# A change to a kernel

A Trainium2 kernel in Tile for eight cores. Each change is traced through the code before it is run; then its result is given, and at the end why.

## The inputs

From the reference program:

~~~python
D_MODEL = 1024
BATCH = 1
SEQ = 512
DEPTH = 2
GRID_W = 64
CTX_LEN = 256
N_EVEN = (DEPTH + 1) // 2
N_ODD = DEPTH // 2
LAST_EVEN = (DEPTH - 1) - (DEPTH - 1) % 2
EPS = 1e-6
N_MOD = 9
D_FF = 2816
A_HEADS = D_MODEL // 256
A_HEAD_DIM = 64
A_V_DIM = 2 * A_HEAD_DIM
A_WIDTH = A_HEADS * A_V_DIM
Q_BLOCK = 128
ROPE_BASE = 10000.0
ROPE_FREQS = A_HEAD_DIM // 4
B_GROUPS = D_MODEL // 256
B_GROUP_CH = 128
B_WIDTH = B_GROUPS * B_GROUP_CH
B_CHUNK = 128
Q_COLS = A_HEADS * 2 * A_HEAD_DIM
K_COLS = A_HEADS * 2 * A_HEAD_DIM
V_COLS = A_HEADS * A_V_DIM
Z_COLS = 2 * B_WIDTH
IN_COLS = Q_COLS + K_COLS + V_COLS + Z_COLS
MIX_WIDTH = A_WIDTH + B_WIDTH
C_GROUPS = 4
C_GROUP_CH = D_MODEL // C_GROUPS
kernel_name = "hybrid_diffattn_gmlp_fnet_macaron_dit"
_first_inputs = setup_float32
_narrow_inputs = setup_float32
~~~

The reference program's inputs, by name, type and shape, before any split over the cores:

~~~text
x: bfloat16 [1, 512, 1024]
c: bfloat16 [1, 1024]
ctx: bfloat16 [1, 256, 1024]
c_ctx: bfloat16 [1024]
ada_w: bfloat16 [2, 1024, 9216]
ada_b: bfloat16 [2, 9216]
ffn_w_gu: bfloat16 [2, 2, 1024, 5632]
ffn_w_down: bfloat16 [2, 2, 2816, 1024]
mix_w_in: bfloat16 [1, 1024, 2560]
mix_w_out: bfloat16 [1, 1024, 1024]
diff_lambda: bfloat16 [1, 4, 64]
diff_subln_g: bfloat16 [1, 128]
sgu_norm_g: bfloat16 [1, 4, 128]
sgu_norm_b: bfloat16 [1, 4, 128]
sgu_w: bfloat16 [1, 4, 128, 128]
sgu_b: bfloat16 [1, 4, 128]
fourier_w_out: bfloat16 [1, 1024, 1024]
fourier_b_out: bfloat16 [1, 1024]
final_norm_g: bfloat16 [1024]
~~~

## The kernel

This version passes the check below. Parts that the changes do not touch are left out, as marked.

~~~python
import math
import ml_dtypes
import numpy as np
import concourse.bass as bass
from concourse import mybir
BF = mybir.dt.bfloat16
F32 = mybir.dt.float32
I32 = mybir.dt.int32
ALU = mybir.AluOpType
ACT = mybir.ActivationFunctionType
AX = mybir.AxisListType
ET = mybir.EngineType
GROUPS = [list(range(8))]
EPS = 1e-6
EK, EA, EB = 27, 1.5078125 / 8192, 1.6484375 / 8192
assert abs(EK * EA * EB / EPS - 1) < 1e-5
KT = 8
HID = 352
W = 16
LAM_INIT = 0.8 - 0.6 * math.exp(0.0)
GELU_A = 0.044715
GELU_C = math.sqrt(2.0 / math.pi)
def input_shard_spec():
    ab = ("core_a", "core_b")
    return {
        "sgu_w": (None, ab, None, None),
        "sgu_norm_g": (None, ab, None),
        "sgu_norm_b": (None, ab, None),
        "sgu_b": (None, ab, None),
    }
def _own_rows(r):
    return np.array([c * 128 + r * 16 + i for c in range(4) for i in range(16)])
# ... lines 33 to 47 left out
def _perm():
    p = np.zeros((128, 128), np.float32)
    for m in range(128):
        if (m % 32) < 16:
            p[m + 16, m] = -1.0
        else:
            p[m - 16, m] = 1.0
    return p
# ... lines 56 to 72 left out
def kernel(tc, ins, outs):
# ... lines 74 to 94 left out
    ):
        def psum(shape, dt=F32):
            return psp.tile(shape, dt, name="b", tag="b")
        def plong(shape, dt=F32):
            return plp.tile(shape, dt, name="h", tag="h")
        def after(ld, trig):
            if trig is not None:
                tc.add_manual_dep(
                    ld.ins, trig.ins.name,
                    mybir.DependencyInfo(mybir.DependencyClass.Sync, mybir.DependencyReason.DATA),
                    reason="pace",
                )
            return ld
        def warm(n):
            ps = psum([128, 512])
            for i in range(n):
                pe.matmul(ps[:].rearrange("p (a b) -> p a b", a=4), ones_ms[:], ones_ms[:].unsqueeze(1).to_broadcast([128, 4, 128]), start=(i == 0), stop=(i == n - 1))
        def bc(ap, w):
            return ap.unsqueeze(2).to_broadcast([ap.shape[0], ap.shape[1], w])
        def xpair(name):
            return xch.tile([128, 2, 8, 128], BF, name=name, tag="x4k", bufs=12)
        def xbufs(name, n):
            ps = [xpair(f"{name}{i}") for i in range(n // 2)]
            return [ps[i // 2][:, i % 2] for i in range(n)]
        ident = cst.tile([128, 128], BF, name="ident")
        pool.dma_start(out=ident[:], in_=ident_d[:, :])
        cvec = cst.tile([16, 128], BF, name="cvec")
# ... lines 122 to 126 left out
        xrow = cst.tile([128, 1024], BF, name="xrow", tag="t2")
# ... lines 128 to 130 left out
        crow = cst.tile([32, 1024], BF, name="crow", tag="paT0")
        sync.dma_start(out=crow[:], in_=csrc[:, bass.ds(pid * 16, 16), :])
        ada0 = wts.tile([128, 8, 1152], BF, name="ada0", tag="ada")
        a0f = ada0[:].rearrange("p a b -> p (a b)")
        def ada_load(l, col, n, name, wt, trig=None, parts=1, eng=sync, pid=pid):
            bt = cst.tile([1, n], BF, name=name + "b")
            src = ins["ada_w"][l, :, bass.ds(pid * n + col, n)].rearrange("(t p) n -> p t n", p=128)
            for q in range(len(trig) if isinstance(trig, list) else parts):
                sl = slice(q * 8 // parts, (q + 1) * 8 // parts)
                tr = trig[q] if isinstance(trig, list) else trig
                after(eng.dma_start(out=wt[:, sl, :], in_=src[:, sl, :]), tr)
            after(eng.dma_start(out=bt[:], in_=ins["ada_b"][l:l + 1, bass.ds(pid * n + col, n)]), trig[0] if isinstance(trig, list) else trig)
            return wt, bt
        adaA = ada_load(0, 0, 256, "adaA", a0f[:, 0:2048].rearrange("p (a b) -> p a b", a=8), eng=act, pid=apid)
        def ffn_tiles():
            return (wff.tile([128, 8, 2, HID], BF, name="gu"), wff.tile([128, 3, 1024], BF, name="dn"))
        def load_gu(wt, l, f, hf, trig=None, lo=0, hi=8):
            after(sync.dma_start(
                out=wt[0][:, lo:hi, hf, :],
                in_=ins["ffn_w_gu"][l, f, lo * 128:hi * 128, bass.ds(pid * HID + hf * 2816, HID)].rearrange("(t p) n -> p t n", p=128)), trig)
        def load_dn(wt, l, f, trig=None):
            wd = ins["ffn_w_down"][l, f, bass.ds(pid * HID, HID), :]
            after(sync.dma_start(out=wt[1][:, 0:2, :], in_=wd[0:256, :].rearrange("(t p) n -> p t n", p=128)), trig)
            after(sync.dma_start(out=wt[1][0:96, 2, :], in_=wd[256:352, :]), trig)
# ... lines 155 to 157 left out
        ones_ms = cst.tile([128, 128], BF, name="ones_ms")
        pool.memset(ones_ms[:], 1.0 / 1024)
        lamv = cst.tile([128, 2, 2], F32, name="lamv")
        pool.memset(lamv[:], 1.0)
        dmy = cst.tile([128, 2], F32, name="dmy")
        ones2 = cst.tile([128, 2], F32, name="ones2")
        pool.memset(ones2[:], 1.0)
        epst = cst.tile([128, 1], F32, name="epst")
        pool.memset(epst[:], EPS * 9.0 / 64.0)
        def table(func):
            act.activation(out=dmy[:], in_=ones2[:], func=func)
        ones_r = cst.tile([1, 128], BF, name="ones_r")
        pool.memset(ones_r[:], 1.0)
        epsr = cst.tile([EK, 128], BF, name="epsr")
        pool.memset(epsr[:], EA)
        epsw = cst.tile([EK, 32], BF, name="epsw")
        pool.memset(epsw[:], EB)
        def square(xv, w):
            sq = wk.tile([128, 8, w], BF, name=f"sq{w}")
            act.activation(out=sq[:], in_=xv, func=ACT.Square)
            return sq
        def mean_sq(sq, w, eps=True):
            ps = psum([128, w])
            for k in range(KT):
                pe.matmul(ps[:], ones_ms[:], sq[:, k, :], start=(k == 0), stop=(not eps and k == KT - 1))
            if eps:
                pe.matmul(ps[:], epsr[:], epsw[:, 0:w], start=False, stop=True)
            return ps
        def mean_wide(sq):
            ps = psum([128, KT, W])
            pe.matmul(ps[:], ones_ms[:], sq[:], start=True, stop=False, skip_group_check=True)
            pe.matmul(ps[:, 0, :], epsr[:], epsw[:, 0:W], start=False, stop=True, skip_group_check=True)
            v = wk.tile([128, W], F32, name="ms")
            dve.tensor_reduce(out=v[:], in_=ps[:].rearrange("p k w -> p w k"), axis=AX.X, op=ALU.add)
            return v
        def weave(*gens):
            gens = list(gens)
            while gens:
                for g in list(gens):
                    if next(g, gens) is gens:
                        gens.remove(g)
        def rsqrt83_g(v, shape):
            n = shape[1]
            y = wk.tile(shape, F32, name=f"rs_y{n}")
            t = wk.tile(shape, F32, name=f"rs_t{n}")
# ... lines 203 to 212 left out
            return y
        def rsqrt83(v, shape):
            out = []
            def run():
                out.append((yield from rsqrt83_g(v, shape)))
            weave(run())
            return out[0]
        def root83(v, shape, bias):
            s = wk.tile(shape, F32, name=f"rs_t{shape[1]}")
            y = wk.tile(shape, F32, name=f"rs_y{shape[1]}")
            act.activation(out=s[:], in_=v, func=ACT.Sqrt, scale=9.0 / 64.0, bias=bias)
            dve.reciprocal(out=y[:], in_=s[:])
            return y
        class Norm:
            def __init__(self, xv, w, sc, sh, outv):
                self.xv, self.w, self.sc, self.sh, self.outv = xv, w, sc, sh, outv
                self.fast = self.wide = False
            def scale(self):
                self.xs = wk.tile([128, 8, self.w], F32, name=f"xs{self.w}")
                dve.tensor_tensor(out=self.xs[:], in0=self.xv, in1=bc(self.sc, self.w), op=ALU.mult)
            def square(self):
                self.sq = square(self.xv, self.w)
            def finish_g(self):
                w = self.w
                if self.fast:
                    y = root83(mean_sq(self.sq, w, False)[:], [128, w], epst[:, 0:1])
                else:
                    y = yield from rsqrt83_g((mean_wide(self.sq) if self.wide else mean_sq(self.sq, w))[:], [128, w])
                yb = y[:].unsqueeze(1).to_broadcast([128, 8, w])
                yield
                if self.sh is None:
                    dve.tensor_tensor(out=self.outv, in0=self.xs[:], in1=yb, op=ALU.mult)
                else:
                    dve.tensor_tensor(out=self.xs[:], in0=self.xs[:], in1=yb, op=ALU.mult)
                    yield
                    dve.tensor_tensor(out=self.outv, in0=self.xs[:], in1=bc(self.sh, w), op=ALU.add)
            def finish(self):
                weave(self.finish_g())
        def prep(src, add, mul, name):
            t = cst.tile([128, 8], F32, name=name)
            dve.tensor_scalar(out=t[:], in0=src, scalar1=mul, scalar2=add, op0=ALU.mult, op1=ALU.add)
            return t[:]
        R38 = 3.0 / 8.0
        scale1 = lambda src, name: prep(src, R38, R38, name)
        class Block:
            def __init__(self, cc):
                self.cc, self.i = cc, 0
            def send(self, dst, src, **k):
                cc = self.cc
                sem = cc.sems[self.i]
                self.i += 1
                inc = cc.remote_dma_broadcast_einops(dst, src, remote_sem=sem, **k)
                cc.wait_inc(sem, inc, acquire=[dst])
                return cc.last_trigger
            def gather(self, dst, src, pat="R p f -> S p R f", **sizes):
                return self.send(dst, src, repeat=pat, sizes=sizes or None)
            def a2a(self, dst, src):
                return self.send(dst, src, rearrange="R p S f -> S p R f")
        def ada_mm(wb, ntile, nv, name, later=False):
            wt, bt = wb
            mine = cst.tile([128, ntile, nv], F32, name=f"mine{name}")
            ps = (plong if later else psum)([128, ntile, nv])
            def part(t):
                for k in range(KT):
                    pe.matmul(ps[:, t, :], wt[:, k, t * 128:(t + 1) * 128], scT[:, 0:nv, k], start=(k == 0), stop=False, skip_group_check=True)
                pe.matmul(ps[:, t, :], bt[0:1, t * 128:(t + 1) * 128], ones_r[0:1, 0:nv], start=False, stop=True, skip_group_check=True)
# ... lines 279 to 283 left out
            def copy():
                dve.tensor_copy(out=mine[:], in_=ps[:])
                return mine
            return copy()
        def ada(blk, wb, ntile, nv, name, ev):
            mine = ada_mm(wb, ntile, nv, name)
            t = blk.gather(ev[:], mine[:].rearrange("p a b -> p (a b)"))
            return ev[:].rearrange("p r (t v) -> p (r t) v", v=nv), t
        xT = cst.tile([128, 8, 64], F32, name="xT")
        cT = cst.tile([128, 8, 32], F32, name="cT")
        xcol = lambda c: xT[:, :, c * W:(c + 1) * W]
        acts = {}
        sent = {}
        def up(key, wt, evf, hts, later=False):
            gu = wt[0]
            if key not in acts:
                acts[key] = wk.tile([128, 3, 128], BF, name="actT", bufs=3)
            a = acts[key]
            fin = []
            for ht in hts:
                m = 128 if ht < 2 else 96
                ps = psum([128, 2, 128])
                for hf in range(2):
                    for k in range(KT):
                        pe.matmul(ps[0:m, hf, :].rearrange("p (r w) -> p r w", w=W), gu[:, k, hf, ht * 128:ht * 128 + m], evf(k),
                                  start=(k == 0), stop=(k == KT - 1))
                def evac(ht=ht, m=m, ps=ps):
                    s = wk.tile([128, 128], BF, name="sil", bufs=3)
                    act.activation(out=s[0:m, :], in_=ps[0:m, 0, :], func=ACT.Silu)
                    dve.tensor_tensor(out=a[0:m, ht, :], in0=s[0:m, :], in1=ps[0:m, 1, :], op=ALU.mult)
                if later:
                    fin.append(evac)
                else:
                    evac()
            return fin
        class Down:
            def __init__(self, blk, key, wt, rcv):
                self.blk, self.dn, self.a, self.rcv = blk, wt[1], acts.pop(key), rcv
                self.snd = wk.tile([128, 8, 8, W], BF, name="snd", bufs=2)
            def half(self, b):
                ps = psum([128, 4, 128])
                for j in range(4):
                    mt = b * 4 + j
                    for t in range(3):
                        kk = 128 if t < 2 else 96
                        pe.matmul(ps[:, j, :], self.dn[0:kk, t, mt * 128:(mt + 1) * 128], self.a[0:kk, t, :], start=(t == 0), stop=(t == 2))
                act.activation(out=self.snd[:, :, b * 4:b * 4 + 4, :], in_=ps[:].rearrange("p j (s w) -> p s j w", w=W), func=ACT.Copy)
            def part(self, b, mid=None):
                snd = self.snd[:, b * 4:b * 4 + 4].rearrange("p a c w -> p (a c w)")
                ps = psum([128, 4, 128])
                for t in range(3):
                    if t == 2 and mid:
                        mid()
                    for j in range(4):
                        mt = b * 4 + j
                        kk = 128 if t < 2 else 96
                        pe.matmul(ps[:, j, :], self.dn[0:kk, t, mt * 128:(mt + 1) * 128], self.a[0:kk, t, :], start=(t == 0 and j == 0),
                                  stop=(t == 2 and j == 3), skip_group_check=True)
                act.activation(out=snd.rearrange("p (s k w) -> p s k w", s=8, k=4), in_=ps[:].rearrange("p j (s w) -> p s j w", w=W), func=ACT.Copy)
                dst = self.rcv.rearrange("p r f -> p (r f)")[:, b * 512:(b + 1) * 512].rearrange("p (r f) -> p r f", r=8)
                return self.blk.a2a(dst, snd.rearrange("p (s f) -> p s f", s=8))
            def send(self):
                return self.blk.a2a(self.rcv, self.snd[:].rearrange("p s k w -> p s (k w)"))
        class Post:
            def __init__(self, rcv, xv, gate, sc, sh, ship, on_pe=False, wide=None):
                self.rcv, self.xv, self.gate, self.ship, self.on_pe = rcv, xv, gate, ship, on_pe
                self.hh = wk.tile([128, 8, W], BF, name="hh", bufs=3)
                self.norm = Norm(xv, W, sc, sh, self.hh[:])
                self.norm.wide = not on_pe if wide is None else wide
            def a_g(self):
                t = wk.tile([128, 8, W], F32, name="red")
                if self.on_pe:
                    ps = psum([128, 128])
                    for r in range(8):
                        pe.matmul(ps[:], ident[:], self.rcv[:, r, :], start=(r == 0), stop=(r == 7))
                    src = ps
                else:
                    src = wk.tile([128, 128], F32, name="redr")
                    dve.tensor_reduce(out=src[:], in_=self.rcv.rearrange("p r f -> p f r"), axis=AX.X, op=ALU.add)
                    yield
                dve.tensor_tensor(out=t[:], in0=src[:].rearrange("p (k w) -> p k w", w=W), in1=bc(self.gate, W), op=ALU.mult)
                yield
                dve.tensor_tensor(out=self.xv, in0=self.xv, in1=t[:], op=ALU.add)
                yield
                self.norm.scale()
            def a(self):
                weave(self.a_g())
            def b(self):
                self.norm.square()
            def c(self):
                self.norm.finish()
                return self.ship(self.hh)
            def all(self):
                self.a()
                self.b()
                return self.c()
        class PostRow(Post):
            def __init__(self, rcv, xv, gate, sc, shrow, ship, on_pe=False, fast=False):
                super().__init__(rcv, xv, gate, sc, None, ship, on_pe)
                self.shrow, self.fast = shrow, fast
                self.norm.scale = self.scale
            def half_g(self, b):
                ks = slice(4 * b, 4 * b + 4)
                src = self.rcv.rearrange("p r f -> p (r f)")[:, b * 512:(b + 1) * 512].rearrange("p (r f) -> p r f", r=8)
                ps = psum([128, 4, W])
                for r in range(8):
                    pe.matmul(ps[:], ident[:], src[:, r, :], start=(r == 0), stop=(r == 7))
                t = wk.tile([128, 4, W], F32, name="redh")
                xv = self.xv[:, ks, :]
                dve.tensor_tensor(out=t[:], in0=ps[:], in1=bc(self.gate[:, ks], W), op=ALU.mult)
                yield
                dve.tensor_tensor(out=xv, in0=xv, in1=t[:], op=ALU.add)
                if b == 0:
                    self.norm.sq = wk.tile([128, 8, W], BF, name=f"sq{W}")
                act.activation(out=self.norm.sq[:, ks, :], in_=xv, func=ACT.Square)
                yield
                dve.tensor_tensor(out=self.hh[:, ks, :], in0=xv, in1=bc(self.norm.sc[:, ks], W), op=ALU.mult)
            def scale(self):
                dve.tensor_tensor(out=self.hh[:], in0=self.xv, in1=bc(self.norm.sc, W), op=ALU.mult)
            def b(self):
                self.norm.square()
            def turn(self):
                self.ps = psum([128, 128], BF)
                pe.transpose(self.ps[:], self.hh[:].rearrange("p k w -> p (k w)"), ident[:])
            def mean_a(self):
                self.part = psum([128, 1])
                pe.matmul(self.part[:], self.norm.sq[:].rearrange("p k w -> p (k w)"), ones_ms[:, 0:1], start=True, stop=True)
            def mean_b(self):
                self.cp = wk.tile([128, 1], BF, name="cp")
                dve.tensor_copy(out=self.cp[:], in_=self.part[:])
            def mean_c(self):
                self.ms = psum([128, 1])
                pe.matmul(self.ms[:], samew, self.cp[:], start=True, stop=self.fast)
                if not self.fast:
                    pe.matmul(self.ms[:], epsr[:], epsw[:, 0:1], start=False, stop=True)
            def c(self):
                y = root83(self.ms[:], [128, 1], epst[:, 0:1]) if self.fast else rsqrt83(self.ms[:], [128, 1])
                hr = wk.tile([128, 128], BF, name="hr")
                if self.shrow is None:
                    dve.tensor_scalar(out=hr[:], in0=self.ps[:], scalar1=y[:, 0:1], scalar2=None, op0=ALU.mult)
                else:
                    dve.scalar_tensor_tensor(out=hr[:], in0=self.ps[:], scalar=y[:, 0:1], in1=self.shrow[:], op0=ALU.mult, op1=ALU.add)
                return self.ship(hr)
        def shipper(blk, dst):
            return lambda hh: blk.gather(dst, hh[:].rearrange("p k w -> p (k w)"))
        def tail(p, q, fill=lambda n: None):
            h0, h1 = q.half_g(0), q.half_g(1)
            next(h0)
            fin = p.norm.finish_g()
            for g in (fin, h0, fin, h1, h0, fin, h1, fin, h1, fin):
                next(g, None)
            fill(0)
            q.turn()
            q.mean_a()
            next(fin, None)
            q.mean_b()
            next(fin, None)
            p.ship(p.hh)
            q.mean_c()
            fill(1)
            return q.c()
        pend = []
        def step(key, wt, rhs, dn=None, post=None, defer=False):
            t = None
            up(key, wt, rhs, [0])
            p = pend.pop() if pend else None
            if p:
                p.norm.finish()
            if dn:
                dn.half(0)
            if post:
                post.a()
            if dn:
                dn.half(1)
                t = dn.send()
            up(key, wt, rhs, [1])
            if p:
                sent[key - 1] = p.ship(p.hh)
            if post:
                post.b()
            up(key, wt, rhs, [2])
            if post and defer:
                pend.append(post)
            elif post:
                sent[key] = post.c()
            return t
        evA = xch.tile([128, 8, 4], F32, name="evA")
        evB1 = xch.tile([128, 8, 6], F32, name="evB1")
# ... lines 472 to 476 left out
        with tc.collective(replica_groups=GROUPS, shared_outs=outsA, sems=18, stream="a") as cc:
            A = Block(cc)
            scv = cst.tile([16, 128], BF, name="scv")
# ... lines 480 to 489 left out
            scT = cst.tile([128, 2, 8], BF, name="scT")
            dve.tensor_copy(out=scT[:].rearrange("p a b -> p (a b)"), in_=pt[:])
            xn0 = cst.tile([128, 2, 8, W], BF, name="xn0")
# ... lines 493 to 510 left out
            shx = cst.tile([128, 8], F32, name="shx")
            dve.tensor_copy(out=shx[:], in_=sh_x)
            sc_c = scale1(mA[:, 8:16, 1], "sc1c")
            evmt = cst.tile([128, 2, 8, 8, W], BF, name="evm", tag="t4")
            evm = [evmt[:, c] for c in range(2)]
            def mod0(c):
                for k in range(KT):
                    o, i = evm[c][:, :, k, :], ej0[:, c, :, k, :]
                    if k % 3 == 1:
                        act.activation(out=o, in_=i, func=ACT.Identity, scale=sc_x[:, k:k + 1], bias=shx[:, k:k + 1])
                    else:
                        dve.tensor_scalar(out=o, in0=i, scalar1=sc_x[:, k:k + 1], scalar2=shx[:, k:k + 1], op0=ALU.mult, op1=ALU.add)
            nj = []
            for j, (xv, sc, sh) in enumerate([(xT[:, :, 32:64], sc_x, sh_x), (cT[:], sc_c, sh_c)]):
                hj = cst.tile([128, 8, 32], BF, name=f"hj{j}")
                nj.append((Norm(xv, 32, sc, sh, hj[:]), hj))
            def send_j(j, fin=None):
                weave(fin or nj[j][0].finish_g())
                return A.gather(ej[j + 1].rearrange("p r k w -> p r (k w)"), nj[j][1][:].rearrange("p k w -> p (k w)"))
            def rhs1(n):
                if n < 2:
                    return lambda k: evm[n][:, :, k, :]
                return lambda k: ej[n // 2][:, :, k, (n % 2) * W:(n % 2 + 1) * W]
            views1 = [xcol(c) for c in range(4)] + [cT[:, :, 0:W], cT[:, :, W:2 * W]]
            mods = {}
            def post1(n):
                sfx = "x" if n < 4 else "c"
                dst = hev[n // 2][:, n % 2].rearrange("p r k w -> p r (k w)")
                return Post(rcv1[n], views1[n], mods["g1" + sfx], mods["sc2" + sfx], mods["sh2" + sfx], shipper(A, dst), n >= 4)
            w_in = wts.tile([128, 8, 5, 128], BF, name="w_in", tag="win")
            w_out = wts.tile([128, 8, 1024], BF, name="w_out", tag="wo")
            ropek = cst.tile([128, 2, 512], BF, name="ropek")
            ropeq = cst.tile([128, 2, 256], BF, name="ropeq")
            perm = cst.tile([128, 128], BF, name="perm")
            lamt = cst.tile([128, 4, 64], BF, name="lamt")
            sublng = cst.tile([128, 1], BF, name="sublng")
            sgug = cst.tile([128, 1], BF, name="sgug")
            sgubB = cst.tile([128, 128], BF, name="sgubB")
            sgubs = cst.tile([1, 128], BF, name="sgubs")
            sguw = cst.tile([128, 128], BF, name="sguw")
            ffn2 = ffn_tiles()
            def load_win(j, trig):
                after(sync.dma_start(out=w_in[:, :, j, :], in_=ins["mix_w_in"][0, :, bass.ds(head * 128 + j * 512, 128)].rearrange("(t p) n -> p t n", p=128)), trig)
            def load_wout(q, trig):
                after(sync.dma_start(out=w_out[:, q * 2:q * 2 + 2, :], in_=ins["mix_w_out"][0, q * 256:(q + 1) * 256, :].rearrange("(t p) n -> p t n", p=128)), trig)
            qT = cst.tile([128, 256], BF, name="qT")
            kT = cst.tile([128, 768], BF, name="kT")
            vrow = cst.tile([128, 6, 128], BF, name="vrow")
            gT = cst.tile([128, 2, 2, 128], BF, name="gT")
            def pair(k, j):
                return hev[j][:, :, :, k, :]
            def qrhs(k, j):
                return hev[j][:, bass.ds(half, 1), :, k, :]
            def proj(j, rhs, out):
                for k in range(KT):
                    pe.matmul(out, w_in[:, k, j, :], rhs(k), start=(k == 0), stop=(k == KT - 1))
            class Rope:
                def __init__(self, blk, rhs, n, table, dst, scale=1.0):
                    self.scale = scale
                    self.ps = psum([128, n])
                    proj(blk, rhs, self.ps[:])
                    self.n, self.dst, self.table = n, dst, table
                def mul(self):
                    n = self.n
                    self.t = wk.tile([128, 2, 256], BF, name="rt", bufs=3)
                    dve.tensor_tensor(out=self.t[:, :, 0:n], in0=self.ps[:].unsqueeze(1).to_broadcast([128, 2, n]), in1=self.table, op=ALU.mult)
                def finish(self):
                    ps = psum([128, self.n])
                    pe.matmul(ps[:], ident[:], self.t[:, 0, 0:self.n], start=True, stop=False)
                    pe.matmul(ps[:], perm[:], self.t[:, 1, 0:self.n], start=False, stop=True)
                    act.activation(out=self.dst, in_=ps[:], func=ACT.Copy, scale=self.scale)
            class Values:
                def __init__(self, j):
                    self.j = j
                    ps = psum([128, 256])
                    proj(2, lambda k: pair(k, j), ps[:])
                    self.vt = wk.tile([128, 256], BF, name="vt", bufs=3)
                    if j == 2:
                        dve.tensor_copy(out=self.vt[:], in_=ps[:])
                    else:
                        act.activation(out=self.vt[:], in_=ps[:], func=ACT.Copy)
                def finish(self):
                    pv = psum([128, 2, 128], BF)
                    for c in range(2):
                        pe.transpose(pv[:, c, :], self.vt[:, c * 128:(c + 1) * 128], ident[:])
                    dst = vrow[:, 2 * self.j:2 * self.j + 2, :]
                    dve.tensor_copy(out=dst, in_=pv[:])
            def kx(j):
                return Rope(1, lambda k: pair(k, j), 256, ropek[:, :, j * 256:(j + 1) * 256], kT[:, j * 256:(j + 1) * 256])
            def qx(j):
                return Rope(0, lambda k: qrhs(k, j), 128, ropeq[:, :, j * 128:(j + 1) * 128], qT[:, j * 128:(j + 1) * 128], -0.125)
            class Gelu:
                def __init__(self, j):
                    self.j = j
                    ps = psum([128, 2, 128])
                    proj(4, lambda k: qrhs(k, j), ps[:, 0, :])
                    proj(3, lambda k: qrhs(k, j), ps[:, 1, :])
                    self.ps = ps
                    self.x = wk.tile([128, 2, 128], F32, name="gx")
                    self.z = wk.tile([128, 2, 128], F32, name="gz")
                def start(self):
                    act.activation(out=self.x[:], in_=self.ps[:], func=ACT.Copy)
                    act.activation(out=self.z[:], in_=self.ps[:], func=ACT.Square, scale=math.sqrt(GELU_A))
                    pool.tensor_tensor(out=self.z[:], in0=self.z[:], in1=self.x[:], op=ALU.mult)
                    pool.tensor_tensor(out=self.z[:], in0=self.z[:], in1=self.x[:], op=ALU.add)
                def tanh(self):
                    act.activation(out=self.z[:], in_=self.z[:], func=ACT.Tanh, scale=GELU_C)
                    for p in range(2):
                        pool.tensor_tensor(out=self.z[:, p], in0=self.z[:, p], in1=self.x[:, p], op=ALU.mult)
                        pool.tensor_tensor(out=gT[:, self.j, p], in0=self.z[:, p], in1=self.x[:, p], op=ALU.add)
# ... lines 621 to 668 left out
            adaB2t = wts.tile([128, 8, 512], BF, name="adaB2t")
# ... lines 670 to 690 left out
            sguwT = cst.tile([128, 128], BF, name="sguwT")
# ... lines 692 to 696 left out
            sguT = cst.tile([128, 128], F32, name="sguT")
# ... lines 698 to 707 left out
            ada1 = wts.tile([128, 8, 1152], BF, name="ada1", tag="ada")
# ... lines 709 to 721 left out
            lprod = cst.tile([128, 2, 64], F32, name="lprod")
            dve.tensor_tensor(out=lprod[:], in0=lamt[:, 0::2, :], in1=lamt[:, 1::2, :], op=ALU.mult)
            lsum = cst.tile([128, 2], F32, name="lsum")
            dve.tensor_reduce(out=lsum[:], in_=lprod[:], axis=AX.X, op=ALU.add)
            lexp = cst.tile([128, 2], F32, name="lexp")
            pat = cst.tile([128, 4, 512], BF, name="pat", tag="t4")
            za = cst.tile([128, 4], F32, name="za")
            ma = cst.tile([128, 4], F32, name="ma")
            psa = {}
            def score_mm(j):
                g, m = j // 2, j % 2
                psa[j] = psum([128, 512])
                pe.matmul(psa[j][:], qT[m * 64:(m + 1) * 64, g * 128:(g + 1) * 128], kT[m * 64:(m + 1) * 64, 0:512], start=True, stop=True)
            def score_a(j):
                dve.tensor_reduce(out=ma[:, j:j + 1], in_=psa[j][:], axis=AX.X, op=ALU.min)
                act.activation(out=pat[:, j, :], in_=psa[j][:], func=ACT.Exp, bias=ma[:, j:j + 1], scale=-1.0, accum_out=za[:, j:j + 1])
            paT = []
            def trans_a(g, copy):
                pt = psum([128, 2, 4, 128], BF)
                for m in range(2):
                    for kc in range(4):
                        pe.transpose(pt[:, m, kc, :], pat[:, g * 2 + m, kc * 128:(kc + 1) * 128], ident[:])
                t = cst.tile([128, 2, 4, 128], BF, name=f"paT{g}", tag=f"paT{g}")
                copy(t, pt)
                paT.append(t)
# ... lines 747 to 751 left out
        evB2 = xch.tile([128, 8, 4], F32, name="evB2")
        ysr = xch.tile([128, 8, 2, W], BF, name="ysr")
        yar = xch.tile([128, 8, 2, W], BF, name="yar")
        evL1 = xch.tile([128, 8, 9], F32, name="evL1")
        ev2 = xbufs("ev2_", 4)
        rcv2 = xbufs("rcv2_", 4)
        ev3 = xbufs("ev3_", 4)
        outsB = [evB2[:], ysr[:], yar[:], evL1[:]] + ev2 + rcv2 + ev3
        def evr(ev):
            return lambda k: ev[:, :, k * W:(k + 1) * W]
        with tc.collective(replica_groups=GROUPS, shared_outs=outsB, sems=16, stream="b") as cc:
            B = Block(cc)
# ... lines 764 to 770 left out
            mb = cst.tile([128, 4], F32, name="mb")
# ... lines 772 to 782 left out
            mx = cst.tile([128, 4], F32, name="mx")
            dve.tensor_tensor(out=mx[:], in0=mb[:], in1=ma[:], op=ALU.min)
            dma_ = cst.tile([128, 4], F32, name="dmx")
            dve.tensor_tensor(out=dma_[:], in0=mx[:], in1=ma[:], op=ALU.subtract)
            alp = cst.tile([128, 4], F32, name="alp")
            zb = cst.tile([128, 4], F32, name="zb")
            pb = cst.tile([128, 4, 256], BF, name="pb", tag="t2")
            poa = plong([128, 4, 128])
            ptb = []
            pbT = cst.tile([128, 4, 2, 128], BF, name="pbT")
            def exp_b(j):
                act.activation(out=pb[:, j, :], in_=psb[j % 2][:, j // 2, :], func=ACT.Exp, bias=mx[:, j:j + 1], scale=-1.0, accum_out=zb[:, j:j + 1])
            def trans_b(g):
                ptb.append(psum([128, 2, 2, 128], BF))
                for m in range(2):
                    for kc in range(2):
                        pe.transpose(ptb[g][:, m, kc, :], pb[:, 2 * g + m, kc * 128:(kc + 1) * 128], ident[:])
            def values_a(g):
                for m in range(2):
                    for kc in range(4):
                        pe.matmul(poa[:, g * 2 + m, :], paT[g][:, m, kc, :], vrow[:, kc, :], start=(kc == 0), stop=(kc == 3))
# ... lines 804 to 819 left out
            poaS = cst.tile([128, 4, 128], BF, name="poaS")
            def scale_a(g):
                dve.tensor_tensor(out=poaS[:, 2 * g:2 * g + 2], in0=poa[:, 2 * g:2 * g + 2], in1=alp[:, 2 * g:2 * g + 2].unsqueeze(2).to_broadcast([128, 2, 128]), op=ALU.mult)
# ... lines 823 to 826 left out
            zz = cst.tile([128, 4], F32, name="zz")
            fb = cst.tile([128, 4], F32, name="fb")
# ... lines 829 to 834 left out
            oos = [cst.tile([128, 128], F32, name=f"oo{g}") for g in range(2)]
# ... lines 836 to 845 left out
            vgs = cst.tile([128, 2, 128], F32, name="vgs", tag="vg")
# ... lines 847 to 854 left out
            oss = cst.tile([128, 2], F32, name="oss")
            ojunk = cst.tile([128, 2, 128], F32, name="ojunk", tag="oj")
            for g in range(2):
                act.activation(out=ojunk[:, g, :], in_=oos[g][:], func=ACT.Square, accum_out=oss[:, g:g + 1])
            st = cst.tile([128, 2, 6], F32, name="lnst")
            ag = cst.tile([128, 2, 2], F32, name="lnag")
# ... lines 861 to 864 left out
            ov = cst.tile([128, 4], F32, name="ov")
# ... lines 866 to 868 left out
            subg = cst.tile([128, 1], F32, name="subg")
            sgugf = cst.tile([128, 1], F32, name="sgugf")
            pL1 = plong([128, 9, 1])
            def ada_l1(k0):
                for k in range(k0, k0 + 4):
                    for t in range(9):
                        pe.matmul(pL1[:, t, :], ada1[:, k, t * 128:(t + 1) * 128], scT[:, 0:1, k], start=(t == 0 and k == 0), stop=False, skip_group_check=True)
                for t in range(9 if k0 else 0):
                    pe.matmul(pL1[:, t, :], adaL1[1][0:1, t * 128:(t + 1) * 128], ones_r[0:1, 0:1], start=False, stop=(t == 8), skip_group_check=True)
            yn = cst.tile([128, 2, 128], BF, name="yn")
# ... lines 879 to 884 left out
            yas = cst.tile([128, 8, 2, W], BF, name="yas", tag="yas")
# ... lines 886 to 888 left out
            lnx = cst.tile([128, 2, 128], BF, name="lnx")
# ... lines 890 to 895 left out
            mixd = cst.tile([128, 2, 128], F32, name="mixd", tag="oj")
            dve.scalar_tensor_tensor(out=mixd[:], in0=psx[:], scalar=sgugf[:, 0:1], in1=sguT[:].unsqueeze(1).to_broadcast([128, 2, 128]), op0=ALU.mult, op1=ALU.add)
            yss = cst.tile([128, 8, 2, W], BF, name="yss")
# ... lines 899 to 918 left out
            class Mixed:
                def __init__(self, blk, ps, g, lo, n, sc, sh, dst):
                    self.ps, self.g, self.lo, self.n, self.w, self.sc, self.sh, self.blk, self.dst = ps, g, lo, n, n * W, sc, sh, blk, dst
                    self.xv = xT[:, :, lo * W:(lo + n) * W]
                def m(self):
                    self.t = wk.tile([128, 8, self.w], F32, name=f"rsd{self.w}", bufs=32 // self.w)
                    dve.tensor_tensor(out=self.t[:], in0=self.ps[:, :, self.lo * W:self.lo * W + self.w], in1=bc(self.g, self.w), op=ALU.mult)
                def a(self):
                    dve.tensor_tensor(out=self.xv, in0=self.xv, in1=self.t[:], op=ALU.add)
                    self.sq = square(self.xv, self.w)
                def scale(self):
                    self.xs = wk.tile([128, 8, self.w], F32, name=f"xs{self.w}")
                    dve.tensor_tensor(out=self.xs[:], in0=self.xv, in1=bc(self.sc, self.w), op=ALU.mult)
                def mean(self):
                    self.ms = mean_sq(self.sq, self.w, self.lo > 0)
                def c(self):
                    weave(self.c_g())
                    return self.trig
                def c_g(self):
# ... lines 938 to 944 left out
                    hh = wk.tile([128, self.n, 8, W], BF, name=f"hh{self.n}", bufs=3 - self.n)
                    dve.tensor_tensor(out=hh[:].rearrange("p c k w -> p k c w"), in0=self.xs[:].rearrange("p k (c w) -> p k c w", w=W),
                                      in1=self.sh.unsqueeze(2).unsqueeze(3).to_broadcast([128, 8, self.n, W]), op=ALU.add)
                    for c in range(self.n):
                        self.trig = self.blk.gather(self.dst[self.lo + c], hh[:, c].rearrange("p k w -> p (k w)"))
            def mixed(blk, ps, g, sc, sh, dst, fill, first, rest):
                m = [Mixed(blk, ps, g, lo, n, sc, sh, dst) for lo, n in ((0, 1), (1, 1), (2, 2))]
                m[0].m()
# ... lines 953 to 974 left out
            mineL1 = cst.tile([128, 9, 1], F32, name="mineL1")
# ... lines 976 to 978 left out
            wfo = wts.tile([128, 8, 1024], BF, name="wfo", tag="wo")
            def load_wfo(q, trig):
                after(sync.dma_start(out=wfo[:, q * 2:q * 2 + 2, :], in_=ins["fourier_w_out"][0, q * 256:(q + 1) * 256, :].rearrange("(t p) n -> p t n", p=128)), trig)
# ... lines 982 to 992 left out
            def post2(c):
                return Post(rcv2[c], xcol(c), mods["g3"], m1["sc1"], m1["sh1"], shipper(B, ev3[c]), c >= 2, True)
# ... lines 995 to 1019 left out
        rcv3 = xbufs("rcv3_", 4)
        hrw = xbufs("hrw_", 4)
        ev4 = xbufs("ev4_", 4)
        outsC = rcv3 + hrw + ev4
        fou = wts.tile([128, 2560], BF, name="fou", tag="win")
# ... lines 1025 to 1027 left out
        bout = cst.tile([1, 1024], BF, name="bout")
        finr = cst.tile([8, 128], BF, name="finr")
        ffn4 = ffn_tiles()
        with tc.collective(replica_groups=GROUPS, shared_outs=outsC, sems=13, stream="a") as cc:
            C = Block(cc)
            def row_ship(blk, dst):
                return lambda hr: blk.gather(dst, hr[:], "R (k w) f -> S (R w) k f", k=8, w=W)
            def turn_ship(blk, dst):
                def ship(hh):
                    ps = psum([128, 128], BF)
                    pe.transpose(ps[:], hh[:].rearrange("p k w -> p (k w)"), ident[:])
                    hr = wk.tile([128, 128], BF, name="hr")
                    act.activation(out=hr[:], in_=ps[:], func=ACT.Copy)
                    return row_ship(blk, dst)(hr)
                return ship
            def post3(c):
                if c < 3:
                    return Post(rcv3[c], xcol(c), m1["g1"], m1["sc2"], m1["sh2"], turn_ship(C, hrw[c]), c > 0, c < 2)
                return PostRow(rcv3[c], xcol(c), m1["g1"], m1["sc2"], shrow, row_ship(C, hrw[c]), True, True)
            pf = []
            def seq(t):
                if not pf:
                    pf.extend([plong([128, 4, 128]), plong([128, 4, 128])])
                for ft in range(8):
                    pe.matmul(pf[ft // 4][:, ft % 4, :], hrw[t][:, ft, :], dftl[:, t].rearrange("p a b -> p (a b)"),
                              start=(t == 0 and ft % 4 == 0), stop=(t == 3 and ft % 4 == 3), skip_group_check=True)
            dn.blk, dn.rcv = C, rcv3[0]
            tr[0] = dn.send()
            up(1, ffn3, evr(ev3[1]), [1, 2])
            after(sync.dma_start(out=dftl, in_=dseq_d[bass.ds(pid, 1)].rearrange("o p a b c -> (o p) a b c")), tr[0])
            after(sync.dma_start(out=dftc, in_=dch_d[:, :, :, :]), tr[0])
            after(sync.dma_start(out=bout[:], in_=ins["fourier_b_out"][:, :]), tr[0])
            after(sync.dma_start(out=finr[:], in_=ins["final_norm_g"][:].rearrange("(k p) -> k p", p=128)), tr[0])
            tr[1] = step(2, ffn3, evr(ev3[2]), Down(C, 1, ffn3, rcv3[1]), post3(0), True)
            load_dn(ffn4, 1, 1, tr[1])
            samew = cst.tile([128, 8, W], BF, name="samew")
            dve.tensor_reduce(out=samew[:, 0, :], in_=ident[:].rearrange("p (k w) -> p w k", w=W), axis=AX.X, op=ALU.max)
            dve.tensor_copy(out=samew[:, 1:8, :], in_=samew[:, 0:1, :].to_broadcast([128, 7, W]))
            samew = samew[:].rearrange("p k w -> p (k w)")
            shb = cst.tile([128, 8, W], BF, name="shb", tag="yas")
            dve.tensor_copy(out=shb[:], in_=bc(m1["sh2"], W))
            shrow = cst.tile([128, 128], F32, name="shrow", tag="vg")
            tr[2] = step(3, ffn3, evr(ev3[3]), Down(C, 2, ffn3, rcv3[2]), post3(1), True)
            load_wfo(2, tr[2])
            pfg = psum([128, 8], BF)
            pe.transpose(pfg[:], finr[:], ident[0:8, 0:8])
            fgf = cst.tile([128, 8], F32, name="fgf")
            dve.tensor_scalar(out=fgf[:], in0=pfg[:], scalar1=R38, scalar2=None, op0=ALU.mult)
            psh = psum([128, 128], BF)
            pe.transpose(psh[:], shb[:].rearrange("p k w -> p (k w)"), ident[:])
            act.activation(out=shrow[:], in_=psh[:], func=ACT.Copy)
            p1, p2, p3 = pend.pop(), post3(2), post3(3)
            dn = Down(C, 3, ffn3, rcv3[3])
            dn.part(0)
            fin = p1.norm.finish_g()
            next(fin)
            tr[3] = dn.part(1)
            for _ in range(4):
                next(fin)
            p2a = p2.a_g()
            next(p2a)
            next(fin, None)
            next(p2a)
            weave(fin, p2a)
            warm(2)
            p1.ship(p1.hh)
            load_wfo(3, tr[3])
            seq(0)
            p2.b()
            table(ACT.Sqrt)
            trl = tail(p2, p3, lambda i: warm(2))
            seq(1)
            load_gu(ffn4, 1, 1, 0, trl)
            load_gu(ffn4, 1, 1, 1, trl)
            pm2 = psum([128, 8, 64])
            for mt in range(8):
                pe.matmul(pm2[:, mt, :], bout[0:1, mt * 128:(mt + 1) * 128], ones_r[0:1, 0:64], start=(mt == 0), stop=False, skip_group_check=True)
            seq(2)
            warm(2)
            seq(3)
            for h in range(2):
                act.activation(out=ab[:, 4 * h:4 * h + 2].rearrange("p a b c -> p a (b c)"), in_=pf[h][:, 0:2], func=ACT.Copy)
                dve.tensor_copy(out=ab[:, 4 * h + 2:4 * h + 4].rearrange("p a b c -> p a (b c)"), in_=pf[h][:, 2:4])
            fT = cst.tile([128, 8, 64], BF, name="fT")
# ... lines 1112 to 1125 left out
            for kh in range(2):
                for mt in range(8):
                    for kt in range(kh * 4, kh * 4 + 4):
                        pe.matmul(pm2[:, mt, :], wfo[:, kt, mt * 128:(mt + 1) * 128], fT[:, kt, :], start=False, stop=(mt == 7 and kt == 7), skip_group_check=True)
            mixed(C, pm2, m1["g2"], m1["sc3"], m1["sh3"], ev4, lambda: warm(7), lambda: up(0, ffn4, evr(ev4[0]), [0, 1], True), lambda: up(0, ffn4, evr(ev4[0]), [2]))
        rcv4 = xbufs("rcv4_", 4)
        fe = xbufs("fe_", 4)
        with tc.collective(replica_groups=GROUPS, shared_outs=rcv4 + fe, sems=9, stream="b") as cc:
            E = Block(cc)
            def store(c, trig=None):
                after(sync.dma_start(out=out[0, c * 128:(c + 1) * 128, :], in_=fe[c].rearrange("p a b -> p (a b)")), trig)
            def post4(c):
                ship = (turn_ship if c < 3 else row_ship)(E, fe[c])
                def done(h):
                    ship(h)
                    if c:
                        store(c)
                if c < 3:
                    return Post(rcv4[c], xcol(c), m1["g3"], fgf[:], None, done, c == 2)
                return PostRow(rcv4[c], xcol(c), m1["g3"], fgf[:], None, done, True, True)
            step(1, ffn4, evr(ev4[1]), Down(E, 0, ffn4, rcv4[0]))
            step(2, ffn4, evr(ev4[2]), Down(E, 1, ffn4, rcv4[1]), post4(0), True)
            step(3, ffn4, evr(ev4[3]), Down(E, 2, ffn4, rcv4[2]), post4(1), True)
            p1, p2, p3 = pend.pop(), post4(2), post4(3)
            dn = Down(E, 3, ffn4, rcv4[3])
            dn.part(0)
            fin = p1.norm.finish_g()
            next(fin)
            store(0, dn.part(1))
            for _ in range(4):
                next(fin)
            p2a = p2.a_g()
            next(p2a)
            next(fin, None)
            next(p2a)
# ... lines 1161 to 1166 left out
~~~

## The check

Each version is built for the chip and then run in the instruction-level simulator with its race detector on. The run must end, and the outputs must be finite and agree with the reference within bounds. A version can fail by a data race, a semaphore race, a deadlock, NaN or inf, wrong values, a read of memory that it has not written, or a refusal by the build. The simulator fills memory that was never written with NaN and refuses most reads of bytes that still belong to an earlier tile. Tile gives a tile its slot at its first write; tiles of one tag take their slots in the order in which the code first writes them, while other ready work may be reordered; a deadlock over slots is found when the kernel is built.

## Change 1, to the kernel above

~~~diff
--- before.py
+++ after.py
@@ -378,9 +378,9 @@
                 self.b()
                 return self.c()
         class PostRow(Post):
-            def __init__(self, rcv, xv, gate, sc, shrow, ship, on_pe=False, fast=False):
-                super().__init__(rcv, xv, gate, sc, None, ship, on_pe)
-                self.shrow, self.fast = shrow, fast
+            def __init__(self, rcv, xv, gate, sc, shrow, ship):
+                super().__init__(rcv, xv, gate, sc, None, ship)
+                self.shrow = shrow
                 self.norm.scale = self.scale
             def half_g(self, b):
                 ks = slice(4 * b, 4 * b + 4)
@@ -405,19 +405,14 @@
             def turn(self):
                 self.ps = psum([128, 128], BF)
                 pe.transpose(self.ps[:], self.hh[:].rearrange("p k w -> p (k w)"), ident[:])
-            def mean_a(self):
-                self.part = psum([128, 1])
-                pe.matmul(self.part[:], self.norm.sq[:].rearrange("p k w -> p (k w)"), ones_ms[:, 0:1], start=True, stop=True)
-            def mean_b(self):
-                self.cp = wk.tile([128, 1], BF, name="cp")
-                dve.tensor_copy(out=self.cp[:], in_=self.part[:])
-            def mean_c(self):
-                self.ms = psum([128, 1])
-                pe.matmul(self.ms[:], samew, self.cp[:], start=True, stop=self.fast)
-                if not self.fast:
-                    pe.matmul(self.ms[:], epsr[:], epsw[:, 0:1], start=False, stop=True)
+            def mean(self, b):
+                if b == 0:
+                    self.ms = psum([128, 1])
+                for k in range(4 * b, 4 * b + 4):
+                    pe.matmul(self.ms[:], self.norm.sq[:, k, :].unsqueeze(1).to_broadcast([128, 8, W]), ones_ms[:, 0:1],
+                              start=(k == 0), stop=(k == 7), skip_group_check=True)
             def c(self):
-                y = root83(self.ms[:], [128, 1], epst[:, 0:1]) if self.fast else rsqrt83(self.ms[:], [128, 1])
+                y = root83(self.ms[:], [128, 1], epst[:, 0:1])
                 hr = wk.tile([128, 128], BF, name="hr")
                 if self.shrow is None:
                     dve.tensor_scalar(out=hr[:], in0=self.ps[:], scalar1=y[:, 0:1], scalar2=None, op0=ALU.mult)
@@ -428,22 +423,21 @@
             return lambda hh: blk.gather(dst, hh[:].rearrange("p k w -> p (k w)"))
         def tail(p, q, fill=lambda n: None):
             h0, h1 = q.half_g(0), q.half_g(1)
-            next(h0)
             fin = p.norm.finish_g()
-            for g in (fin, h0, fin, h1, h0, fin, h1, fin, h1, fin):
+            weave(h0)
+            for g in (fin, fin, h1, fin, h1, fin, h1):
                 next(g, None)
+            q.mean(0)
             fill(0)
             q.turn()
-            q.mean_a()
-            next(fin, None)
-            q.mean_b()
-            next(fin, None)
+            q.mean(1)
+            for _ in range(3):
+                next(fin, None)
             p.ship(p.hh)
-            q.mean_c()
             fill(1)
             return q.c()
         pend = []
-        def step(key, wt, rhs, dn=None, post=None, defer=False):
+        def step(key, wt, rhs, dn=None, post=None, defer=False, last=False):
             t = None
             up(key, wt, rhs, [0])
             p = pend.pop() if pend else None
@@ -452,16 +446,27 @@
             if dn:
                 dn.half(0)
             if post:
-                post.a()
+                g = post.a_g()
+                if last:
+                    next(g)
+                else:
+                    weave(g)
             if dn:
                 dn.half(1)
                 t = dn.send()
             up(key, wt, rhs, [1])
             if p:
                 sent[key - 1] = p.ship(p.hh)
-            if post:
+            if last:
+                for _ in range(1 if post.on_pe else 2):
+                    next(g)
+                up(key, wt, rhs, [2])
+                weave(g)
                 post.b()
-            up(key, wt, rhs, [2])
+            else:
+                if post:
+                    post.b()
+                up(key, wt, rhs, [2])
             if post and defer:
                 pend.append(post)
             elif post:
@@ -1032,18 +1037,21 @@
             C = Block(cc)
             def row_ship(blk, dst):
                 return lambda hr: blk.gather(dst, hr[:], "R (k w) f -> S (R w) k f", k=8, w=W)
-            def turn_ship(blk, dst):
+            def turn_ship(blk, dst, on_dve):
                 def ship(hh):
                     ps = psum([128, 128], BF)
                     pe.transpose(ps[:], hh[:].rearrange("p k w -> p (k w)"), ident[:])
                     hr = wk.tile([128, 128], BF, name="hr")
-                    act.activation(out=hr[:], in_=ps[:], func=ACT.Copy)
+                    if on_dve:
+                        dve.tensor_copy(out=hr[:], in_=ps[:])
+                    else:
+                        act.activation(out=hr[:], in_=ps[:], func=ACT.Copy)
                     return row_ship(blk, dst)(hr)
                 return ship
             def post3(c):
                 if c < 3:
-                    return Post(rcv3[c], xcol(c), m1["g1"], m1["sc2"], m1["sh2"], turn_ship(C, hrw[c]), c > 0, c < 2)
-                return PostRow(rcv3[c], xcol(c), m1["g1"], m1["sc2"], shrow, row_ship(C, hrw[c]), True, True)
+                    return Post(rcv3[c], xcol(c), m1["g1"], m1["sc2"], m1["sh2"], turn_ship(C, hrw[c], c == 2), c > 0, c < 2)
+                return PostRow(rcv3[c], xcol(c), m1["g1"], m1["sc2"], shrow, row_ship(C, hrw[c]))
             pf = []
             def seq(t):
                 if not pf:
@@ -1060,14 +1068,10 @@
             after(sync.dma_start(out=finr[:], in_=ins["final_norm_g"][:].rearrange("(k p) -> k p", p=128)), tr[0])
             tr[1] = step(2, ffn3, evr(ev3[2]), Down(C, 1, ffn3, rcv3[1]), post3(0), True)
             load_dn(ffn4, 1, 1, tr[1])
-            samew = cst.tile([128, 8, W], BF, name="samew")
-            dve.tensor_reduce(out=samew[:, 0, :], in_=ident[:].rearrange("p (k w) -> p w k", w=W), axis=AX.X, op=ALU.max)
-            dve.tensor_copy(out=samew[:, 1:8, :], in_=samew[:, 0:1, :].to_broadcast([128, 7, W]))
-            samew = samew[:].rearrange("p k w -> p (k w)")
             shb = cst.tile([128, 8, W], BF, name="shb", tag="yas")
             dve.tensor_copy(out=shb[:], in_=bc(m1["sh2"], W))
             shrow = cst.tile([128, 128], F32, name="shrow", tag="vg")
-            tr[2] = step(3, ffn3, evr(ev3[3]), Down(C, 2, ffn3, rcv3[2]), post3(1), True)
+            tr[2] = step(3, ffn3, evr(ev3[3]), Down(C, 2, ffn3, rcv3[2]), post3(1), True, True)
             load_wfo(2, tr[2])
             pfg = psum([128, 8], BF)
             pe.transpose(pfg[:], finr[:], ident[0:8, 0:8])
@@ -1095,7 +1099,7 @@
             seq(0)
             p2.b()
             table(ACT.Sqrt)
-            trl = tail(p2, p3, lambda i: warm(2))
+            trl = tail(p2, p3, lambda i: warm(3 - i))
             seq(1)
             load_gu(ffn4, 1, 1, 0, trl)
             load_gu(ffn4, 1, 1, 1, trl)
@@ -1135,17 +1139,17 @@
             def store(c, trig=None):
                 after(sync.dma_start(out=out[0, c * 128:(c + 1) * 128, :], in_=fe[c].rearrange("p a b -> p (a b)")), trig)
             def post4(c):
-                ship = (turn_ship if c < 3 else row_ship)(E, fe[c])
+                ship = turn_ship(E, fe[c], c == 2) if c < 3 else row_ship(E, fe[c])
                 def done(h):
                     ship(h)
                     if c:
                         store(c)
                 if c < 3:
                     return Post(rcv4[c], xcol(c), m1["g3"], fgf[:], None, done, c == 2)
-                return PostRow(rcv4[c], xcol(c), m1["g3"], fgf[:], None, done, True, True)
+                return PostRow(rcv4[c], xcol(c), m1["g3"], fgf[:], None, done)
             step(1, ffn4, evr(ev4[1]), Down(E, 0, ffn4, rcv4[0]))
             step(2, ffn4, evr(ev4[2]), Down(E, 1, ffn4, rcv4[1]), post4(0), True)
-            step(3, ffn4, evr(ev4[3]), Down(E, 2, ffn4, rcv4[2]), post4(1), True)
+            step(3, ffn4, evr(ev4[3]), Down(E, 2, ffn4, rcv4[2]), post4(1), True, True)
             p1, p2, p3 = pend.pop(), post4(2), post4(3)
             dn = Down(E, 3, ffn4, rcv4[3])
             dn.part(0)
~~~

### Trace

1. Hunks in order.
   - `PostRow.__init__` loses `on_pe`, `fast`.
   - `mean_a/b/c` (a [128,1] PSUM tile `part`, SBUF `cp`, a second PSUM tile, `samew`) become `mean(b)`, eight accumulating matmuls into one PSUM tile `ms`.
   - `c()` always takes `root83`.
   - `tail` is reordered: all of `h0` now precedes the first step of `fin`, touching tags `sq16`, `redh`, `hh`, `b`.
   - `step` gains `last`, which splits `a_g` around `dn.half(1)`, `up [1]` and `up [2]`.
   - `turn_ship` gains `on_dve`.
   - `samew` is deleted.
   - The key-3 steps of blocks C and E pass `last=True`, the `warm` counts change, and the `post3`/`post4` calls are adapted.

2. Names and signatures. Do all callers match? `post3` builds `PostRow(rcv, xv, g1, sc2, shrow, ship)` and `post4` passes `fgf[:], None, done`: six arguments for six parameters. `super().__init__` gets `on_pe=False`, so `norm.wide` becomes True, but a `PostRow` is used only through `half_g`, `turn`, `mean` and `c`; `finish_g` never runs on it in the printed lines. `turn_ship` has three arguments at both printed calls. The printed user of `samew` was `mean_c`, now gone. Lines 1161 to 1166 are not printed, so the second `tail` call is taken as unchanged.

3. Value of `mean`. The stationary operand for k is `sq[:, k, :].unsqueeze(1).to_broadcast([128, 8, W])`, so column m = a*16+w holds sq[p,k,w]. The moving operand is `ones_ms[:, 0:1]`, 1/1024 in each partition. So ms[a*16+w] = sum over k and p of sq[p,k,w]/1024. Row a*16+w of the transposed `hh` (`"p k w -> p (k w)"`) belongs to token w, so each row gets its token's full mean square. The old code summed p first, then k through `samew`, with a bf16 rounding between. The quantity is the same, with one rounding less. `root83` adds `epst` = EPS*9/64 as before, since `fast` was True at both constructions.

4. Is the stationary operand legal? It has 128 partitions, dims [8 at step 0, 16 at step 1], so 128 columns, bf16, in SBUF. The Trainium skill's SBUF page says dim 0 fixes the partitions and later dims are element steps inside the partition; a step of 0 stays in the row. Steps 0 and 1 also lie inside the column-step range that the TensorE page gives for fast weight load. `warm` uses the same broadcast form, but as the moving operand; whether the builder takes several free dims on the stationary side is not shown. That question remains as a residual risk, not a finding. Free sizes agree: 128 output partitions, one output column.

5. PSUM accumulation in `ms`. Trips: b=0 gives k=0 (`start=True`), 1, 2, 3; b=1 gives k=4, 5, 6, 7 (`stop=True`). Between the two halves come `fill(0)` and `turn`, each into its own tile; a PSUM tile is padded to one bank, so their `start` cannot clear the bits of `ms`. The PSUM page states that a `first_mm` clears the bank holding its output only. k=0 overwrites, the seven others add. The reader, `root83`, comes after k=7 and depends on the tile.

6. Are the read parts of `sq` written first? In `tail`, `weave(h0)` runs `half_g(0)` to its end: `sq[:, 0:4]` and `hh[:, 0:4]`. The loop `(fin, fin, h1, fin, h1, fin, h1)` gives `h1` three steps: matmuls and gate multiply; add and Square of `sq[:, 4:8]`; `hh[:, 4:8]`. `half_g` has two yields, so the third `next` finishes it. Thus `mean(0)`, `turn` and `mean(1)` all follow their writers. `self.norm.sq` is made in `half_g(0)`, which now runs first.

7. Slot order for `sq16`. `p2.b()` writes p2's `sq`; now q's `sq` is first written before `mean_sq` of p2 appears in the code. With one slot (the pool's default count is not printed) can this lock? q's Square then waits for the release of p2's `sq`, which needs p2's mean matmuls. Those need p2's `sq` (written) and a `b` slot. The `b` tiles written earlier in the code are the `h0` tile, freed by the DVE gate multiply, and older ones; none needs q's `sq`. The next DVE work of `h0`, the `hh` write, reads `xv` and `norm.sc`, not `sq`. So the matmuls become ready, the slot is released and Square proceeds. No cycle arises with one slot or two.

8. Other tags in `tail`. `redh`: h0's tile is consumed by its add before h1 writes its own. `hh` has three slots for p1, p2, q, and q's was already written before p2's in the old order. In `b`, held to the end are `ms` and the `turn` tile, as before; the p2 mean, `h1`, `warm` and p2's transpose tiles come and go. `ms` is now held from `mean(0)`, one `warm` tile longer. `warm` has no reader and blocks nobody.

9. Count of `fin` steps. Old: five in the loop plus two more is 7. New: four in the loop plus `range(3)` is 7. The yields inside `rsqrt83_g` are partly left out, but the total before `p.ship(p.hh)` is unchanged, so `hh` of p2 is as complete as before.

10. `step` with `last`, key 3 in block C: `post3(1)` has `on_pe=True`. The first `next(g)` does the matmuls and gate multiply (yield 1). `range(1)` does the add (yield 2). `weave(g)` after `up [2]` runs `scale`. In block E: `post4(1)` has `on_pe=False`. First `next`: `redr` reduction; then `range(2)`: multiply, add (yield 3); `weave`: `scale`. No generator runs out inside a bare `next`. `post.b()` follows the add. `post` is then deferred with both `xs` and `sq` present for `p1.norm.finish_g()`. The pending p has finished with `xs16` and `sq16` by `p.norm.finish()` at the top, so single slots would still turn over.

11. `turn_ship` on DVE: `dve.tensor_copy` from a bf16 PSUM transpose into bf16 SBUF `hr`. The Trainium skill lets VectorE read PSUM in any dtype at its element alignment. It is one tensor input with an SBUF output, and `trans`-style copies in `Values.finish` have the same form. The `hr` tag's order, p2 then q, is kept.

12. Removed waits: the DVE `cp` round trip goes away together with its PSUM tile, leaving Square → matmul → Sqrt, tracked through `sq` and `ms`. `warm(3 - i)` gives 3 and 2, both with a proper `stop`. SBUF use only falls, by `samew` and `cp`.

13. Weighing: no certain or possible fault emerged. The riskiest new access is the broadcast stationary operand of `mean`; the line `.unsqueeze(1).to_broadcast([128, 8, W])` with `start=(k == 0), stop=(k == 7)` gives the right sum, and only an unseen builder check on that operand could refuse it. Next is the earlier q `sq16` write, closed by step 7. The forecast is that the version passes.

Verdict before the run: it passes the check (chance of passing: 85 in 100).

### Result

The version was refused by the build.

~~~text
AssertionError: matmul: the stationary operand (lhsT) lowers to [[128, 128], [0, 8], [1, 16]], which must be a [K, M] pattern with exactly one free dimension (got 3 dims including the partition dim); slice or rearrange lhsT so its free dims merge (the compiler back end: "RHS AP can only have one free dimension")
~~~

## Trying a fix

Step 4 of the trace left this open as its residual risk. In `mean`, `.unsqueeze(1).to_broadcast([128, 8, W])` lowers to `[0, 8], [1, 16]`: two free dims that cannot merge, where the stationary operand may have one.

~~~diff
--- before.py
+++ after.py
@@ -395,6 +395,6 @@
                 dve.tensor_tensor(out=xv, in0=xv, in1=t[:], op=ALU.add)
                 if b == 0:
-                    self.norm.sq = wk.tile([128, 8, W], BF, name=f"sq{W}")
-                act.activation(out=self.norm.sq[:, ks, :], in_=xv, func=ACT.Square)
+                    self.norm.sq = wk.tile([128, 2, 3, 4, W], BF, name="sqrow", tag="rsd32", bufs=1)
+                act.activation(out=self.norm.sq[:, b], in_=xv.unsqueeze(1).to_broadcast([128, 3, 4, W]), func=ACT.Square)
                 yield
                 dve.tensor_tensor(out=self.hh[:, ks, :], in0=xv, in1=bc(self.norm.sc[:, ks], W), op=ALU.mult)
@@ -409,7 +409,8 @@
                 if b == 0:
                     self.ms = psum([128, 1])
-                for k in range(4 * b, 4 * b + 4):
-                    pe.matmul(self.ms[:], self.norm.sq[:, k, :].unsqueeze(1).to_broadcast([128, 8, W]), ones_ms[:, 0:1],
-                              start=(k == 0), stop=(k == 7), skip_group_check=True)
+                sq = self.norm.sq[:, b].rearrange("p d k w -> p (d k w)")
+                for j in range(4):
+                    pe.matmul(self.ms[:], sq[:, j * W:j * W + 128], ones_ms[:, 0:1],
+                              start=(b == 0 and j == 0), stop=(b == 1 and j == 3), skip_group_check=True)
             def c(self):
                 y = root83(self.ms[:], [128, 1], epst[:, 0:1])
~~~

Each window is one contiguous run of 128 columns. Column a*16+w of window j holds the square of k = (j+a) mod 4 in its half, so four windows sum the half; the last ends at column 176 of 192. The tile takes 768 bytes per partition, inside the 1024 of `rsd32`, whose printed users stand before or after both tails. Remaining risks are the broadcast input of Square, the shared tag and faults hidden by the early refusal. Chance of passing: 82 in 100.

The patched version passed the check.

The run confirms that the patched version builds and passes in the simulator; it was not run on a chip. The patch cures the fault and keeps `mean(b)`; Square now writes each half three times. "before or after both tails" is false: block C's `mixed` follows the first tail and precedes block E, whose tail is likely in left-out lines. `PostRow.b` still makes the old `[128, 8, W]` tile, unfit for `mean`; no printed line calls it.

## Why change 1 failed

Two free dimensions like these, 8 and 16 long, merge only if the outer step equals the inner step times its count; a repeat of step 0 in front of such a run does not. That the stationary operand may have just one free dimension comes from the message. Before the change, `mean_a` and `mean_c` gave it contiguous tiles flattened to one dimension: the repeat over k was stored in `samew`, and the access pattern of the stationary operand did not have to express it.

On a chip. The build refuses this version, so no program exists and nothing reaches a chip.

The trace in hindsight. Step 4 went wrong. It wrote out the right dimensions, then argued from the SBUF page's partition rule and the TensorE page's column-step range. Those rules concern the partitions and the size of the column step; a pattern that meets both can still have two free dimensions. It left the point as "a residual risk, not a finding", and step 13 named this very operand as the riskiest, yet the forecast still gave 85 for a pass.

The printed code held the hint. Broadcast patterns stand on the moving side, as in `warm`, where the stationary operand is the plain `ones_ms[:]`. The code before the change spent an SBUF tile, `samew`, on a repeat that a step-0 dimension would have expressed if the stationary operand took one in front of a step-1 run. Step 12 counted its removal as a saving and did not ask why it was stored. The patched version again stores a repeat, now of the squares, and takes contiguous windows of it.

Step 8 also miscounts, without bearing on the result: `ms` was first written in `mean_c`, after `p.ship(p.hh)`, so writing it in `mean(0)` holds it over the tile of the first `warm`, the `turn` tile and the transpose tile of p2's ship, not over "one `warm` tile" alone.

To carry over. When a matmul's stationary operand becomes a broadcast or rearranged view, write out its [step, count] pairs and check that the free dimensions merge into one; a step-0 repeat in front of a step-1 run does not, even where the same view is accepted as the moving operand.
